# A change to a kernel

A Trainium2 kernel in raw Bass. Each change is traced through the code before it is run; then its result is given, and at the end why.

## The inputs

From the reference program:

~~~python
D_MODEL = 1024
BATCH = 1
SEQ = 512
DEPTH = 1
NSA_HEADS = 16
NSA_KV_GROUPS = 2
NSA_HEADS_PER_GROUP = NSA_HEADS // NSA_KV_GROUPS
NSA_HEAD_DIM = 64
CMP_BLOCK = 32
CMP_STRIDE = 16
CMP_HIDDEN = 256
SLC_BLOCK = 64
SLC_TOPN = 16
WINDOW = 512
Q_BLOCK = 128
ROPE_THETA = 500000.0
ROPE_DIM = NSA_HEAD_DIM // 4
FORCED_SCORE = 1.0e4
RET_HEADS = 8
RET_KEY_DIM = 64
RET_VAL_DIM = 128
RET_CHUNK = 128
RET_ROPE_THETA = 10000.0
D_FF = 2816
EPS = 1e-6
GN_EPS = 1e-5
NEG_INF = -1e30
NSA_Q_W = NSA_HEADS * NSA_HEAD_DIM
NSA_KV_W = NSA_KV_GROUPS * NSA_HEAD_DIM
NSA_GATE_W = 3 * NSA_HEADS
RET_QK_W = RET_HEADS * RET_KEY_DIM
RET_V_W = RET_HEADS * RET_VAL_DIM
IN_WIDTHS = (NSA_Q_W, NSA_KV_W, NSA_KV_W, NSA_KV_W, NSA_KV_W, NSA_KV_W, NSA_KV_W,
             NSA_GATE_W, RET_QK_W, RET_QK_W, RET_V_W, RET_V_W, 2 * D_MODEL)
D_IN = sum(IN_WIDTHS)
CHUNK = 64
D_MIX = D_MODEL
DIFF_HEADS = 4
DIFF_QK_DIM = 64
DIFF_V_DIM = 2 * DIFF_QK_DIM
DIFF_WIDTH = DIFF_HEADS * DIFF_V_DIM
def setup_inputs(seed=0):
    out = dict(first_inputs(seed))
    for name, value in second_inputs(seed + 1).items():
        if name != "x":
            out[name + "_2"] = value
    return out
def setup_inputs(seed=0):
    import zlib
    import numpy as np
    out = dict(_drawn_inputs(seed))
    spreads = {}
    factors = {'ffn1_norm': 5.458,
     'mix_norm': 4.074,
     'cmp_pos_emb': 3.727,
     'ret_gn_gain': 8.0,
     'ffn2_norm': 7.522,
     'final_norm': 2.933,
     'rel_bias_2': 3.162,
     'ada_b_2': 4.879,
     'norm_g_2': 3.673,
     'diff_q_norm_2': 8.0,
     'diff_k_norm_2': 8.0,
     'diff_lambda_2': 5.944,
     'diff_sub_norm_2': 4.576,
     'mla_q_a_norm_2': 8.0,
     'mla_kv_a_norm_2': 8.0,
     'w_uq_2': 3.551,
     'w_uk_2': 3.914,
     'mla_q_norm_2': 8.0,
     'mla_k_norm_2': 8.0}
    for name, (base, spread) in spreads.items():
        noise = np.random.default_rng([zlib.crc32(name.encode()), seed]).standard_normal(out[name].shape)
        drawn = base * np.exp(spread * noise) if base else spread * noise
        out[name] = __import__('jax').numpy.asarray(drawn.astype(out[name].dtype))
    for name, factor in factors.items():
        out[name] = (out[name] * factor).astype(out[name].dtype)
    return out
~~~

## The kernel

This version passes the check below. Parts that the changes do not touch are left out, as marked.

~~~python
from contextlib import ExitStack
import math
import numpy as np
import concourse.bass as bass
from concourse import mybir
F32 = mybir.dt.float32
F32R = mybir.dt.float32r
BF16 = mybir.dt.bfloat16
I32 = mybir.dt.int32
ALU = mybir.AluOpType
ACT = mybir.ActivationFunctionType
AX = mybir.AxisListType.X
P = 128
S = 512
D = 1024
KD = D // P
NT = S // P
# ... lines 18 to 23 left out
HEADS = 16
# ... lines 25 to 27 left out
NCP = 32
# ... lines 29 to 34 left out
W_RQ, W_RK, W_RV, W_RG, W_GM = 1840, 2352, 2864, 3888, 4912
# ... lines 36 to 69 left out
    for half, rot, theta, cc, cs in ((8, 16, 500000.0, C_COSN, C_SINN), (32, 64, 10000.0, C_COSR, C_SINR)):
# ... lines 71 to 97 left out
def build(nc, A, out):
    ctx = ExitStack()
    with ctx:
        ctx.enter_context(nc.allow_non_contiguous_dma(reason="short vectors of one number a feature"))
        names = {}
        def sem(name):
            if name not in names:
                names[name] = ctx.enter_context(nc.semaphore(name))
            return names[name]
        base = [16512]
        def at(name, shape, dt, offset=None):
            size = int(np.prod(shape[1:])) * 4
            if offset is None:
                offset = base[0]
                base[0] += (size + 31) // 32 * 32
            assert offset + size <= 229344, (name, offset + size)
            return nc.alloc_sbuf_tensor_at(name, shape, dt, offset=offset)
# ... lines 115 to 118 left out
        h_hi = at("h_hi", [P, KD, S], F32R)
        h_lo = at("h_lo", [P, KD, S], F32R)
# ... lines 121 to 124 left out
        ARENA = base[0]
        KB = 1024
# ... lines 127 to 142 left out
        swapped = [at(f"swapped{i}", [P, S], F32, ARENA + kb * KB) for i, kb in enumerate((94, 27, 90, 32))]
# ... lines 144 to 173 left out
        pTc = at("pTc", [P, NT, 4, P], F32, N0 + 16 * KB)
        sc = [at(f"sc{i}", [P, HEADS, NCP], F32, N0 + (34 + 2 * i) * KB) for i in range(2)]
        sstat = at("sstat", [P, 3, HEADS], F32, N0 + 38 * KB)
        kct = [at(f"kct{i}", [P, GROUPS, NCP], F32, N0 + 38 * KB + 512 + 256 * i) for i in range(2)]
        Pm = [at(f"Pm{i}", [P, 2, S], F32, ARENA + (80 + 4 * i) * KB) for i in range(2)]
        PTm = [at(f"PTm{i}", [P, 2, S], F32, ARENA + (88 + 4 * i) * KB) for i in range(2)]
        rq = at("rq", [P, 4, S], F32, N0)
        rk = at("rk", [P, 4, S], F32, N0 + 8 * KB)
# ... lines 182 to 188 stand in the diff
        r_hi = at("r_hi", [P, KD, S], F32R, N0)
        r_lo = at("r_lo", [P, KD, S], F32R, N0 + 16 * KB)
        rout = at("rout", [P, S], F32, N0 + 36 * KB)
        rsil = [at(f"rsil{i}", [P, S], F32, N0 + (32, 34, 40, 42)[i] * KB) for i in range(4)]
        m_hi = at("m_hi", [P, KD, S], F32R, ARENA + 64 * KB)
        m_lo = at("m_lo", [P, KD, S], F32R, ARENA + 80 * KB)
        sg = [cst[:, C_COSN:C_COSN + S], cst[:, C_SINN:C_SINN + S]]
        mixed, mt = cst[:, C_COSR:C_COSR + S], cst[:, C_SINR:C_SINR + S]
# ... lines 197 to 250 left out
        bank = [ctx.enter_context(nc.psum_tensor(f"bank{i}", [P, S], F32)) for i in range(4)]
# ... lines 252 to 261 left out
        def stage(name, items, accs):
            first_slab[name] = len(slabs)
            first_acc[name] = n_acc[0]
            slabs.extend(items)
            n_acc[0] += accs
        def cols_slab(w, *spans, kt=KD):
            parts, c = [], 0
            for c0, c1 in spans:
                parts.append((0, kt, c, c + c1 - c0, w[:, :, c0:c1]))
                c += c1 - c0
            return (parts, kt, c)
        order = []
        def ffn_slabs(f):
            wg, wu = rows(A[f + "_w_gate"][0]), rows(A[f + "_w_up"][0])
            wd = rows(A[f + "_w_down"][0])
            for half in range(2):
# ... lines 278 to 281 left out
                stage(f"{f}_up{half}", items, 2 * HALF_F)
                items = [([(0, HALF_F, 0, P, wd[:, half * HALF_F:(half + 1) * HALF_F, m * P:(m + 1) * P])], HALF_F, P)
                         for m in range(KD)]
                stage(f"{f}_down{half}", items, KD)
        stage("xT", [], 4)
        ffn_slabs("ffn1")
        wi = rows(A["w_in"][0])
        stage("qk", [cols_slab(wi, (c, c + 256)) for c in range(0, W_KS, 256)]
# ... lines 290 to 296 stand in the diff
        for m in range(KD):
            items.append(([(0, 8, 0, P, wi[:, :, W_GM + m * P:W_GM + (m + 1) * P]),
                           (8, 16, 0, P, wna[:, :, m * P:(m + 1) * P])], 16, P))
            items.append(([(0, 8, 0, P, wi[:, :, W_GM + D + m * P:W_GM + D + (m + 1) * P]),
                           (8, 16, 0, P, wnr[:, :, m * P:(m + 1) * P])], 16, P))
        stage("merge", items, 32)
        stage("wout", [cols_slab(rows(A["w_out"][0]), (c, c + 256)) for c in range(0, D, 256)], 8)
        ffn_slabs("ffn2")
        wa, wz = rows(A["ada_w_2"][0]), rows(A["w_in_2"][0])
        stage("cq", [cols_slab(wz, (Z_CQ, Z_CKV)), cols_slab(wz, (Z_CKV, Z_KR), (Z_KR, Z_G), (Z_KR, Z_G))], 4)
        stage("dqa", [cols_slab(wz, (c, c + 256)) for c in range(Z_DQ, Z_DQ + 768, 256)], 6)
        wuq = A["w_uq_2"][0].rearrange("(k p) (h e) -> p k h e", p=P, h=4)
        stage("uq", [([(k, k + 1, 0, 512, wuq[:, k, :, 0:128]) for k in range(2)]
                      + [(k, k + 1, 512, 768, wuq[:, k, :, 128:192]) for k in range(2)], 2, 768)], 6)
        stage("dkb", [cols_slab(wz, (Z_DQ + 768, Z_DQ + 1024))], 2)
        stage("ukv", [([(0, 1, 0, 512, rows(A["w_uk_2"][0])), (1, 2, 0, 512, rows(A["w_uv_2"][0]))], 2, 512)], 8)
        stage("dv", [cols_slab(wz, (c, c + 256)) for c in range(Z_DV, Z_CQ, 256)], 8)
        stage("zg", [cols_slab(wz, (Z_G + c, Z_G + c + 256)) for c in (512, 768, 0, 256)], 8)
        wo2 = rows(A["w_out_2"][0])
        stage("wout2", [cols_slab(wo2[:, k:k + 4, :], (c, c + 512), kt=4) for c in (0, 512) for k in (4, 0)], 8)
        stage("end", [], 0)
# ... lines 318 to 320 left out
        part = lambda name, kb, dt=F32R: at(name, [P, S], dt, ARENA + kb * KB)[:, :]
        q_hi = [part(f"q_hi{h}", kb) for h, kb in enumerate((24, 40, WH, WL))]
        k_hi = [part(f"k_hi{h}", kb) for h, kb in enumerate((26, 42, WH + 2, WL + 2))]
        q_rope = [part(f"q_rope{h}", kb) for h, kb in enumerate((28, 44, WH + 4, WL + 4))]
        kp_hi = [part(f"kp_hi{h}", kb) for h, kb in enumerate((30, 56, WH + 6, WL + 6))]
        KP_AT = (48, 50, 58, 94)
        kp = [part(f"kp{h}", kb, F32) for h, kb in enumerate(KP_AT)]
        kp_lo = [part(f"kp_lo{h}", kb) for h, kb in enumerate(KP_AT)]
# ... lines 329 to 337 left out
        for s, (parts, kt, w) in enumerate(slabs):
            per_slot[s % 2] += 16 * len(parts)
            landed.append(per_slot[s % 2])
        def slab_view(buf, s):
            _, kt, w = slabs[s]
            return buf[:, 0:kt * w].rearrange("p (k w) -> p k w", k=kt)
        s_raw = [sem(f"w_landed{i}") for i in range(2)]
        s_hi, s_lo, s_used = sem("w_hi_ready"), sem("w_lo_ready"), sem("w_used")
        acc_full, acc_free = sem("acc_full"), sem("acc_free")
# ... lines 347 to 387 left out
        def _(sp):
# ... lines 389 to 404 left out
            def swap_halves(src, half, evacuated):
                r = count.get("swaps", 0)
                count["swaps"] = r + 1
                sp.wait_ge(acc_free, evacuated)
# ... lines 409 to 415 left out
            for s, (parts, kt, w) in enumerate(slabs):
# ... lines 417 to 482 left out
                for pair, at_slab in enumerate((first_slab["rv"], first_slab["rv"], first_slab["rg"], first_slab["rg"] + 1)):
# ... lines 484 to 501 left out
        def _(pool):
            def weigh(u):
                hp, t, br = UNITS[u]
                pool.wait_ge(sem("sum_ready"), attended(u))
                for i, b in enumerate(branches(br)):
                    p_, g0 = Pm[u % 2][:, 0, span(t, i)], 6 * hp + 1 + b
                    ins = pool.tensor_scalar(p_, p_, mstat[:, u % 2, 8 * i + 6:8 * i + 7], gates[:, t, g0:g0 + 1], ALU.mult, ALU.mult)
# ... lines 509 to 519 left out
        def tick(ins, name):
            ins.then_inc(sem(name), 1)
            count[name] = count.get(name, 0) + 1
            return count[name]
# ... lines 524 to 533 left out
        def _(act):
            slab_at = [0]
            def split_next():
# ... lines 537 to 544 left out
                act.activation(w_hi[s % 2][:, 0:n], w_raw[s % 2][:, 0:n], ACT.Copy).then_inc(s_hi, 1)
            def each_slab(name, tile_work, per_slab, first=0):
                a = first_acc[name]
                i = names_in_order.index(name)
                n = first_slab[names_in_order[i + 1]] - first_slab[name]
                for s in range(n):
                    if s >= first:
                        split_next()
                    for j in range(per_slab):
                        tile_work(s * per_slab + j, a + s * per_slab + j)
            nothing = lambda i, a: None
            def square(n, k):
                act.wait_ge(acc_free, first_acc[(None, "ffn1_down1", "wout", "ffn2_down1")[n]] + k + 1)
# ... lines 558 to 564 left out
                if n == 3:
                    act.activation(xg[:, k, :], x[:, k, :], ACT.Copy, scale=col[:, G_OUT + k:G_OUT + k + 1]).then_inc(sem("xg_ready"), 1)
            def high(n, k):
                act.wait_ge(acc_free, first_acc[("xT", "ffn1_down1", "wout")[n]] + k + 1)
                g = (G_F1, G_MIX, G_F2)[n] + k
                act.activation(h_hi[:, k, :], x[:, k, :], ACT.Copy, scale=col[:, g:g + 1]).then_inc(sem("h_hi_ready"), 1)
# ... lines 571 to 595 left out
            def split_h():
                for k in range(KD):
                    act.wait_ge(sem("hn_ready"), k + 1)
                    act.activation(h_hi[:, k, :], hn[k % 4][:, :], ACT.Copy).then_inc(sem("h_hi_ready"), 1)
                    if k == 3:
                        split_next()
            def norm_square(src):
# ... lines 603 to 605 left out
                tick(act.activation(nsq[q % 4][:, :], src, ACT.Square), "ssq")
            def norm_sqrt(sums, batch, parts, scale):
# ... lines 608 to 611 left out
                tick(ins, "sstd")
            act.dma_start(vrow[G_F1:G_F1 + KD, :], VECS[0][1]).then_inc(sem("f1_landed"), 16)
            act.wait_ge(sem("eps_set"), 2)
            act.activation(xstat[:, 2, 0:1], col[:, G_EPS:G_EPS + 1], ACT.Copy)
# ... lines 616 to 620 left out
            for k in range(4, KD):
                act.wait_ge(sem("x_full"), k - 3)
                act.activation(h_hi[:, k, :], bank[k][:, :], ACT.Copy, scale=col[:, G_F1 + k:G_F1 + k + 1]).then_inc(sem("h_hi_ready"), 1)
# ... lines 624 to 632 left out
            def ffn(f, n):
                def gate(i, a):
                    if f == "ffn2" and a < first_acc["ffn2_down0"]:
                        prepare(i)
                    if i % 2 == 0:
                        m = count.get("act_gate", 0)
                        act.wait_ge(acc_free, a + 1)
                        tick(act.activation(silu[m % 2][:, :], silu[m % 2][:, :], ACT.Silu), "act_gate")
                for half in range(2):
                    each_slab(f"{f}_up{half}", gate, 2, 1 - half)
# ... lines 643 to 653 left out
                    each_slab(f"{f}_down{half}", tile_done(n) if half else nothing, 1)
# ... lines 655 to 672 left out
            each_slab("qk", nothing, 2, 1)
# ... lines 674 to 677 left out
            each_slab("vg", vg, 2)
# ... lines 679 to 691 left out
            def evac(u, n, maps):
# ... lines 693 to 695 left out
                act.activation(PTm[u % 2][:, 0:maps, 0:n], turned[:, 0:maps, 0:n], ACT.Copy).then_inc(sem("pt_evac"), 1)
# ... lines 697 to 704 left out
            def evac1(u):
# ... lines 706 to 710 left out
                act.activation(pTc[:, t, :, :].rearrange("p j q -> p (j q)"), bank[4][:, :], ACT.Copy).then_inc(sem("pt_evac"), 1)
# ... lines 712 to 719 left out
            each_slab("rqk", nothing, 2)
            def pair_moments(p):
                act.wait_ge(sem("r_pv"), 4 * p + 4)
                for h in (2 * p, 2 * p + 1):
                    act.activation(rv[:, :, h * P:(h + 1) * P], bank[6 + h % 2][:, :].rearrange("p (t n) -> p t n", t=NT), ACT.Square)
                for h in (2 * p, 2 * p + 1):
                    act.activation(ro[:, h, :], bank[6 + h % 2][:, :], ACT.Copy).then_inc(sem("r_o"), 1)
            def value_rows(i, a):
                s, t = i // 4, i % 4
                act.wait_ge(acc_full, a + 1)
# ... lines 730 to 749 stand in the diff
            rg(RH, first_acc["merge"])
            def merge(i, a):
                if i % 2 == 0:
                    j = i // 2
                    act.wait_ge(acc_free, a + 1)
                    act.activation(sg[j % 2], sg[j % 2], ACT.Sigmoid).then_inc(sem("sg_ready"), 1)
            each_slab("merge", merge, 2)
            each_slab("wout", tile_done(2), 2)
# ... lines 758 to 761 left out
            def bias_out(t):
# ... lines 763 to 765 left out
                act.activation(bout[t % 2][:, :], bank[6 + t % 2][:, :], ACT.Copy, scale=1.0 / SCALE).then_inc(sem("bias_out"), 1)
# ... lines 767 to 780 left out
            def latent_squares(i, a):
                if i == 0:
                    act.wait_ge(acc_free, cq0 + 3)
# ... lines 784 to 792 left out
                if i == 4:
                    act.wait_ge(acc_free, dq0 + 4)
# ... lines 795 to 797 left out
            def key_squares(i, a):
                if i == 0:
                    act.wait_ge(acc_free, dq0 + 6)
# ... lines 801 to 804 left out
            def query_squares(i, a):
                if i == 0:
                    act.wait_ge(acc_free, uq0 + 4)
# ... lines 808 to 810 left out
            def rest_squares(i, a):
                if i == 0:
                    bias_out(14)
                    bias_out(15)
                    act.wait_ge(acc_free, dkb0 + 2)
# ... lines 816 to 820 left out
                if i == 7:
                    act.wait_ge(acc_free, ukv0 + 4)
                    for h in (0, 2, 1, 3):
                        norm_square(kn[:, h, :])
            def high_parts(h):
# ... lines 826 to 828 left out
                act.activation(q_hi[h], qm[:, h, :], ACT.Copy).then_inc(sem("head_hi"), 1)
                act.activation(k_hi[h], kn[:, h, :], ACT.Copy).then_inc(sem("head_hi"), 1)
                act.activation(q_rope[h][own, :], qm[own, 4 + h // 2, :], ACT.Copy).then_inc(sem("head_hi"), 1)
                act.activation(kp_hi[h], kp[h], ACT.Copy).then_inc(sem("head_hi"), 1)
            def diff_values(i, a):
# ... lines 834 to 839 left out
                act.wait_ge(acc_free, a)
                s, t = i // 4, i % 4
                act.activation(dv[:, t, s * 256:(s + 1) * 256], bank[a % 4][:, 0:256], ACT.Copy, scale=col[:, G_RST + t:G_RST + t + 1]).then_inc(acc_free, 1)
# ... lines 843 to 848 left out
            each_slab("cq", latent, 2, 1)
            each_slab("dqa", latent_squares, 2)
            each_slab("uq", key_squares, 6)
            each_slab("dkb", query_squares, 2)
            each_slab("ukv", rest_squares, 8)
            each_slab("dv", diff_values, 4)
            def head_out(i):
                act.wait_ge(sem("pv_done"), attended(U0 - 1) + 4 * i + 4)
                act.activation((latent_out + diff_out)[i], bank[6 + i % 2][:, :], ACT.Copy).then_inc(sem("o_free"), 1)
            def weigh_second_map(v):
# ... lines 859 to 861 left out
                act.activation(p1, p1, ACT.Copy, scale=mstat[:, u % 2, 7:8]).then_inc(sem("map1_ready"), 1)
# ... lines 863 to 877 left out
            def zg(i, a):
                if i == 0:
                    norm_sqrt(26, 2, slice(0, P), 1.0 / 128)
                act.wait_ge(acc_free, a + 1)
                act.activation(gate_out[i % 2][:, :], gate_out[i % 2][:, :], ACT.Silu).then_inc(sem("zg_ready"), 1)
                for b in range(2 * i, min(2 * i + 2, N_ROWS)):
                    dst = osb[:, b // 2, b % 2 * 512:b % 2 * 512 + 512]
                    act.wait_ge(sem("row_full"), b + 1)
                    act.activation(dst, row_bank(b)[:, :], ACT.Copy).then_inc(sem("row_out"), 1)
            each_slab("zg", zg, 2)
            each_slab("wout2", nothing, 2)
        @block.tensor
        def _(pe):
            slab_at, acc_at = [0], [0]
            def use_slab():
                s = slab_at[0]
                slab_at[0] += 1
                pe.wait_ge(s_lo, s + 1)
                return slab_view(w_hi[s % 2], s), slab_view(w_lo[s % 2], s)
            def open_acc():
                a = acc_at[0]
                if a >= 4:
                    pe.wait_ge(acc_free, a - 3)
                return bank[a % 4]
            def close_acc(ins):
                ins.then_inc(acc_full, 1)
                acc_at[0] += 1
            def mm3(o, l, r, first, last):
                pe.matmul(o, l[0], r[0], start=first, stop=False)
                pe.matmul(o, l[0], r[1], start=False, stop=False)
                return pe.matmul(o, l[1], r[0], start=False, stop=last)
            def feature_tile(wh, wl, k0, kt, cols, src, width=P, ready=None, between=None, steps=None):
                o = open_acc()
                for k in range(kt):
                    if steps:
                        steps(k)
                    if between and k == (kt + 1) // 2:
# ... lines 915 to 917 left out
                    ins = mm3(o[0:width, :], (wh[:, k0 + k, cols], wl[:, k0 + k, cols]), (src[0][:, k, :], src[1][:, k, :]),
                              k == 0, k == kt - 1)
                close_acc(ins)
            def first_tiles(wh, wl, places, src, ready, between=None):
                o = [open_acc()]
                a = acc_at[0] + 1
                pe.wait_ge(acc_free, a - 3)
                o.append(bank[a % 4])
                for k in range(KD):
# ... lines 927 to 929 left out
                    for i, (k0, cols) in enumerate(places):
                        ins = mm3(o[i][:, :], (wh[:, k0 + k, cols], wl[:, k0 + k, cols]), (src[0][:, k, :], src[1][:, k, :]),
                                  k == 0, k == KD - 1)
                        if k == KD - 1:
                            close_acc(ins)
            def token_tile(wh, wl, kt, src, t, n, k0=0):
                o = open_acc()
                for k in range(kt):
                    ins = mm3(o[:, 0:n], (src[0][:, k, t * P:(t + 1) * P], src[1][:, k, t * P:(t + 1) * P]),
                              (wh[:, k0 + k, 0:n], wl[:, k0 + k, 0:n]), k == 0, k == kt - 1)
                close_acc(ins)
# ... lines 941 to 950 left out
            def norm_sum(weights, quarter, start, stop, again=False):
# ... lines 952 to 955 left out
                if not again:
                    tick(ins, "smm")
            def widen(batch, quarter, row, n=1):
# ... lines 959 to 965 left out
                if n == 1:
                    c = 32 * (quarter % 2) + row
                    tick(pe.matmul(wide_bank(j)[:, :], pick[:, c:c + 1].to_broadcast([P, P]), rs_rows[quarter // 2][:, :], start=True, stop=True), "wide_full")
                    return
                for i in range(2):
                    c = 32 * quarter + row + i
                    ins = pe.matmul(wide_bank(j)[64 * i:64 * i + 64, :], ident[r, c:c + 1].to_broadcast([32, 64]), rs[r, :], start=True, stop=True)
                tick(ins, "wide_full")
# ... lines 974 to 976 left out
            for k in range(KD):
# ... lines 978 to 984 left out
                if k < 4:
                    close_acc(ins)
                else:
                    ins.then_inc(sem("x_full"), 1)
            def opening_tiles():
# ... lines 990 to 993 left out
                for i in range(2):
                    pe.wait_ge(acc_free, acc_at[0] + i - 3)
                    o.append(bank[(acc_at[0] + i) % 4])
                for k in range(KD):
                    pe.wait_ge(sem("h_ready"), k + 1)
                    for i in range(2):
                        pe.matmul(o[i][:, :], wh[:, KD * i + k, :], h_hi[:, k, :], start=k == 0, stop=False)
                        pe.matmul(o[i][:, :], wh[:, KD * i + k, :], h_lo[:, k, :], start=False, stop=False)
                pe.wait_ge(s_lo, 1)
                for i in range(2):
                    for k in range(KD):
                        ins = pe.matmul(o[i][:, :], wl[:, KD * i + k, :], h_hi[:, k, :], start=False, stop=k == KD - 1)
                    close_acc(ins)
            def token_std():
                pe.wait_ge(sem("x_inv"), 1)
                pe.wait_ge(sem("x_out"), 4)
                for t in range(NT):
                    ins = pe.matmul(bank[5][:, t * P:(t + 1) * P], xstat[:, 2, t:t + 1].to_broadcast([P, P]), ident, start=t == 0, stop=t == NT - 1)
                ins.then_inc(sem("nmm"), 1)
            def ffn(f, n):
                for half in range(2):
                    for m in range(HALF_F):
# ... lines 1016 to 1018 left out
                        wh, wl = use_slab()
                        if f == "ffn2" and half == 0 and m == 3:
# ... lines 1021 to 1025 left out
                            pe.matmul(bank[4][:, 4:8], ident[0:32, 31:32].to_broadcast([32, P]), rbt[:, :], start=True, stop=True).then_inc(sem("dcol_full"), 1)
                        if half == 0 and m == 0:
                            first_tiles(wh, wl, ((0, slice(0, P)), (KD, slice(0, P))), (h_hi, h_lo), ("h_ready", 8 * n))
                            big_norm(n)
                            continue
                        feature_tile(wh, wl, 0, KD, slice(0, P), (h_hi, h_lo))
# ... lines 1032 to 1035 left out
                        feature_tile(wh, wl, KD, KD, slice(0, P), (h_hi, h_lo))
# ... lines 1037 to 1042 left out
                    for m in range(KD):
                        wh, wl = use_slab()
# ... lines 1045 to 1048 left out
            for i in range(6):
                wh, wl = use_slab()
                if i == 0:
                    first_tiles(wh, wl, ((0, slice(0, P)), (0, slice(P, 2 * P))), (h_hi, h_lo), ("h_ready", 8))
                    big_norm(1)
                    continue
                for j in range(2):
                    feature_tile(wh, wl, 0, KD, slice(j * P, (j + 1) * P), (h_hi, h_lo))
# ... lines 1057 to 1070 left out
            a0 = acc_at[0]
            for half in range(2):
                wh, wl = use_slab()
                for t in range(NT):
                    if half == 0:
                        pe.wait_ge(acc_free, a0 + t - 3)
                    tokens = slice(t * P, (t + 1) * P)
                    for k in range(4):
                        ins = mm3(bank[(a0 + t) % 4][:, 0:304], (h_hi[:, 4 * half + k, tokens], h_lo[:, 4 * half + k, tokens]),
                                  (wh[:, k, :], wl[:, k, :]), half == 0 and k == 0, half == 1 and k == 3)
                    if half:
                        close_acc(ins)
# ... lines 1083 to 1168 left out
            pe.wait_ge(acc_free, first_acc["rqk"])
# ... lines 1170 to 1193 left out
            for i in range(4):
                wh, wl = use_slab()
                for j in range(2):
                    feature_tile(wh, wl, 0, KD, slice(j * P, (j + 1) * P), (h_hi, h_lo))
            def r_scores(i):
                p, kb = i // 4, i % 4
                if i == 0:
                    pe.wait_ge(sem("rope_done"), 19)
                else:
                    pe.wait_ge(sem("r_m"), 2 * i)
                for e in range(2):
                    q = slice(64 * e, 64 * e + 64)
                    ins = pe.matmul(bank[4 + e][:, 0:S - kb * P], rk[q, p, kb * P:(kb + 1) * P], rq[q, p, kb * P:S], start=True, stop=True)
                ins.then_inc(sem("r_s"), 1)
# ... lines 1208 to 1214 stand in the diff
                    h = 2 * p + e
                    ins = pe.matmul(bank[6 + e][:, kb * P:S], rv[:, kb, h * P:(h + 1) * P], rS[2 * (i % 2) + e][:, 0:S - kb * P],
                                    start=kb == 0, stop=kb == 3)
                ins.then_inc(sem("r_pv"), 1)
            def r_step(i):
                if i < 16:
# ... lines 1221 to 1232 stand in the diff
                    r = slice(32 * (h % 4), 32 * (h % 4) + 32)
                    ins = pe.matmul(bank[4][r, :], sum_row(h // 4), rv[:, :, h * P:(h + 1) * P], start=h < 4, stop=h >= 4)
                ins.then_inc(sem("r_sums"), 1)
            def r_spread(half):
                pe.wait_ge(sem("r_inv"), 1)
                if half:
                    pe.wait_ge(sem("r_scaled"), 4)
                for q in range(4):
                    r = slice(32 * q, 32 * q + 32)
                    c = 32 * q + half
                    ins = pe.matmul(bank[4 + q][:, :], ident[r, c:c + 1].to_broadcast([32, P]), rinv[r, :], start=True, stop=True)
                ins.then_inc(sem("r_wide"), 1)
            for m in range(KD):
# ... lines 1246 to 1259 stand in the diff
                    wh, wl = use_slab()
                    feature_tile(wh, wl, 0, KD, slice(0, P), (h_hi, h_lo))
                    if m == 0 and i == 1:
                        pe.wait_ge(sem("r_ready"), 8)
                    feature_tile(wh, wl, KD, KD, slice(0, P), src)
            for s in range(4):
                wh, wl = use_slab()
# ... lines 1267 to 1274 left out
            def bias_four():
# ... lines 1276 to 1278 left out
                for _ in range(4):
# ... lines 1280 to 1286 left out
                    if g % 4 == 3:
                        for part in range(3):
                            for q in range(4):
                                b = i - 3 + q
                                ins = pe.matmul(bank[6 + t % 2][32 * q:32 * q + 32, :], step_w[3 * (b % 2) + part][:, 16 - 16 * second:48 - 16 * second],
                                                step_of(b)[:, :], start=second + part == 0, stop=second == 1 and part == 2)
                                if part == 2:
# ... lines 1294 to 1338 left out
            def widen_diff(j):
# ... lines 1340 to 1344 left out
                tick(pe.matmul(wide_bank(n)[:, :], both, rs_rows[quarter // 2][:, :], start=True, stop=True), "wide_full")
# ... lines 1346 to 1351 left out
            for s in range(5):
                wh, wl = use_slab()
                if s == 0:
                    first_tiles(wh, wl, ((0, slice(0, P)), (0, slice(P, 2 * P))), (h_hi, h_lo), ("h_ready", 24))
# ... lines 1356 to 1358 left out
                for j in range(2):
                    feature_tile(wh, wl, 0, KD, slice(j * P, (j + 1) * P), (h_hi, h_lo), between=between())
                    beside()
            pe.wait_ge(sem("c_split"), 3)
            wh, wl = use_slab()
# ... lines 1364 to 1366 left out
            wh, wl = use_slab()
            for j in range(2):
                feature_tile(wh, wl, 0, KD, slice(j * P, (j + 1) * P), (h_hi, h_lo), between=between())
                beside()
            wh, wl = use_slab()
# ... lines 1372 to 1375 left out
            for t in range(NT):
                token_tile(wh, wl, 1, cc, t, 512, 1)
                beside()
            def scores2(v):
# ... lines 1380 to 1382 left out
                if v == 0:
                    pe.wait_ge(acc_free, first_acc["zg"] - 3)
# ... lines 1385 to 1410 left out
            for s in range(2):
                wh, wl = use_slab()
                for t in range(NT):
                    if (s, t) == (1, NT - 1):
                        scores2(0)
                    token_tile(wh, wl, KD, (h_hi, h_lo), t, 256)
                    beside()
            pe.wait_ge(acc_free, first_acc["zg"])
# ... lines 1419 to 1436 left out
            for i in range(KD):
                if i % 2 == 0:
                    wh, wl = use_slab()
                feature_tile(wh, wl, 0, KD, slice(i % 2 * P, i % 2 * P + P), (h_hi, h_lo))
# ... lines 1441 to 1452 left out
            for half in range(2):
                a0 = acc_at[0]
                for part in range(2):
                    wh, wl = use_slab()
                    for t in range(NT):
                        if part == 0:
                            pe.wait_ge(acc_free, a0 + t - 3)
                        if (half, part, t) == (0, 0, 0):
                            pe.wait_ge(sem("z_ready"), 4)
                        tokens = slice(t * P, (t + 1) * P)
                        for k in range(4):
                            m = Z_ORDER[4 * part + k]
                            if (half, part, t) == (0, 1, 0):
                                pe.wait_ge(sem("z_ready"), 5 + k)
                            ins = mm3(bank[(a0 + t) % 4][:, :], (z_hi[:, m, tokens], z_lo[:, m, tokens]), (wh[:, k, :], wl[:, k, :]),
                                      part == 0 and k == 0, part == 1 and k == 3)
                        if part:
                            close_acc(ins)
        @block.vector
        def _(dve):
            def done(ins, name="dve_seq"):
                dve.wait_ge(sem(name), tick(ins, name))
            acc_at = [0]
            def take():
                a = acc_at[0]
                acc_at[0] += 1
                dve.wait_ge(acc_full, a + 1)
                return bank[a % 4]
            def free(ins, n=1):
                ins.then_inc(acc_free, n)
            freed = lambda: dve.wait_ge(acc_free, acc_at[0])
            low_at = [0]
            def weights_low(quarter=None):
                s = low_at[0]
                if s >= len(slabs):
                    return
                n = slabs[s][1] * slabs[s][2]
                dve.wait_ge(s_hi, s + 1)
                if quarter is not None and quarter < 3:
                    own = slice(quarter * n // 4, (quarter + 1) * n // 4)
                    dve.tensor_sub(w_lo[s % 2][:, own], w_raw[s % 2][:, own], w_hi[s % 2][:, own])
                    return
                low_at[0] += 1
                if quarter is not None:
                    own = slice(3 * n // 4, n)
                    dve.tensor_sub(w_lo[s % 2][:, own], w_raw[s % 2][:, own], w_hi[s % 2][:, own]).then_inc(s_lo, 1)
                    return
                dve.tensor_sub(w_lo[s % 2][:, 0:n], w_raw[s % 2][:, 0:n], w_hi[s % 2][:, 0:n]).then_inc(s_lo, 1)
# ... lines 1501 to 1619 left out
            def prepare(m):
# ... lines 1621 to 1634 left out
                if m == 2:
                    a0, a1, a2, a3 = (z[:, :] for z in ang)
# ... lines 1637 to 1677 left out
                if m == 5:
# ... lines 1679 to 1681 left out
                    done(dve.tensor_scalar(col[:, G_SUB:G_SUB + 1], col[:, G_SUB:G_SUB + 1], 1.0 - LAM_INIT, None, ALU.mult))
            step_at = [8]
            def steps(i):
# ... lines 1685 to 1687 left out
                tick(dve.tensor_scalar(step_of(i)[:, :], posb, thr[:, b:b + 1], None, ALU.is_ge), "step_ready")
# ... lines 1689 to 1693 left out
            def ffn(f, n):
                for half in range(2):
                    for m in range(HALF_F):
# ... lines 1697 to 1705 left out
                        weights_low()
# ... lines 1707 to 1710 left out
                    if f == "ffn1" and half:
                        dve.wait_ge(sem("ada_full"), 1)
                        dve.wait_ge(sem("gate_b_landed"), 32)
                        tick(dve.tensor_copy(mod_rows[0][:, :], bank[7][:, :]), "mod_rows_ready")
                        for q in (0, 32):
                            tick(dve.tensor_add(mod_rows[1][q:q + 1, :], bank[6][q:q + 1, :], gate_b[q:q + 1, :]), "mod_rows_ready")
                    for m in range(KD):
                        free(dve.scalar_tensor_tensor(x[:, m, :], take()[:, :], 0.5, x[:, m, :], ALU.mult, ALU.add))
# ... lines 1719 to 1723 left out
                        if not (f == "ffn2" and half and m == KD - 1):
                            weights_low()
# ... lines 1726 to 1738 left out
            for j in range(12):
                scale_tile((qT[:, j, :] if j < 8 else (kv_c, kv_s)[(j - 8) // 2][:, j % 2, :]))
                freed()
                if j % 2:
                    weights_low()
# ... lines 1744 to 1746 left out
                if j == 5:
                    dve.wait_ge(sem("mod_full"), 1)
                    done(dve.tensor_add(col[:, G_MOD:G_MOD + 16], bank[7][:, 32:48], col[:, G_ADAB:G_ADAB + 16]))
                    done(dve.scalar_tensor_tensor(col[:, G_MOD + 8:G_MOD + 16], col[:, G_MOD + 8:G_MOD + 16], 1.0, col[:, G_N2:G_N2 + 8], ALU.add, ALU.mult), "mod_ready")
# ... lines 1751 to 1757 left out
                if j >= 8 and j < 10:
                    i = j - 8
                    for g in range(GROUPS):
                        for odd in range(2):
                            q = slice(64 * g, 64 * g + 64)
                            tokens = kv_c[q, i, :].rearrange("p (n c two) -> p two c n", c=8, two=2)[:, odd, :, :]
                            for late in range(2):
                                blocks = T3[64 * odd:64 * odd + 64, i, 8 * late:8 * late + 8, NCP * g:NCP * g + NCMP]
                                place = posT[q, odd, 8 * late:8 * late + 8].unsqueeze(2).to_broadcast([64, 8, NCMP])
                                tick(dve.tensor_add(blocks, tokens[:, :, late:late + NCMP], place), "T3_ready")
                    if i:
                        tick(dve.memset(T3[:, :, :, NCMP:NROW:NCP], 0.0), "T3_ready")
# ... lines 1770 to 1776 left out
            weights_low()
# ... lines 1778 to 1781 left out
            def gelu_in():
# ... lines 1783 to 1785 left out
                done(dve.tensor_scalar(gl[0][:, :], gl[0][:, :], 0.044715, 1.0, ALU.mult, ALU.add))
                done(dve.tensor_mul(gl[0][:, :], gl[0][:, :], hid[:, :]), "gelu_in")
            def gelu_out():
                dve.wait_ge(sem("gelu_tanh"), 1)
                done(dve.scalar_tensor_tensor(hid[:, :], gl[1][:, :], 1.0, hid[:, :], ALU.add, ALU.mult), "hid_cmp_ready")
            def hidden_rows():
                dve.wait_ge(sem("hidT_full"), 1)
                for i in range(2):
                    turned = bank[7][:, 256:512].rearrange("p (c i g n) -> p c i g n", c=2, i=2, g=2)[:, :, i, :, 0:NCMP]
                    done(dve.tensor_scalar(hidT[:, :, i, :, 0:NCMP], turned, 0.5, None, ALU.mult), "dve_seq" if i else "hidT_ready")
# ... lines 1796 to 1804 left out
            def compressed_rope():
                ends = [cst[:, c + 31:c + S:16].unsqueeze(1).to_broadcast([P, GROUPS, NCMP]) for c in (C_COSN, C_SINN)]
# ... lines 1807 to 1814 left out
            def cmp_peaks(u, t):
                n = 8 * t + 8
                s_ = sc[t % 2][:, :, 0:n]
                add = cst[:, C_CADD + t * NCP:C_CADD + t * NCP + n].unsqueeze(1).to_broadcast([P, HEADS, n])
# ... lines 1819 to 1821 left out
                done(dve.tensor_add(s_, bank[2 * (u % 2)][:, :].rearrange("p (h n) -> p h n", h=HEADS)[:, :, 0:n], add))
                done(dve.reduce_max(sstat[:, 0, :], s_, AX))
                done(dve.tensor_sub(s_, s_, sstat[:, 0, :].unsqueeze(2).to_broadcast([P, HEADS, n])), "cmp_in")
            def cmp_weigh(u, t):
# ... lines 1826 to 1828 left out
                if t == 0:
                    done(dve.tensor_mul(s_, s_, cst[:, C_CM01:C_CM01 + n].unsqueeze(1).to_broadcast([P, HEADS, n])))
# ... lines 1831 to 1835 left out
                done(dve.tensor_mul(s_, s_, sstat[:, 2, :].unsqueeze(2).to_broadcast([P, HEADS, n])), "cmp_p")
            def neg_scores(u, i, n, add, scale, j=0):
                s_, m = score_bank(u)[i][:, j * n:j * n + n], 8 * j + 2 + i
                return dve.tensor_tensor_reduce(s_, s_, add, -scale, 3.0e38, ALU.add, ALU.min, mstat[:, u % 2, m:m + 1])
            def peaks(u):
# ... lines 1841 to 1856 left out
                tick(ins, "nm_ready")
            def sums(u, maps):
# ... lines 1859 to 1861 left out
                tick(dve.reciprocal(stat[:, :, 6:6 + maps], stat[:, :, 4:4 + maps]), "sum_ready")
# ... lines 1863 to 1867 left out
            def weigh_second(u):
                hp, t, br = UNITS[u]
                dve.wait_ge(sem("sum_ready"), attended(u))
                for i, b in enumerate(branches(br)):
                    p_, g1 = Pm[u % 2][:, 1, span(t, i)], 6 * hp + 4 + b
                    ins = dve.tensor_scalar(p_, p_, mstat[:, u % 2, 8 * i + 7:8 * i + 8], gates[:, t, g1:g1 + 1], ALU.mult, ALU.mult)
                tick(ins, "p1_ready")
# ... lines 1875 to 1914 left out
            weights_low()
            cosR, sinR = cst[:, C_COSR:C_COSR + S], cst[:, C_SINR:C_SINR + S]
            def rope_r(j):
                r = (rq, rk)[j // 4][:, j % 4, :]
                rope(r, cosR, sinR, [(r, (0, P))])
            for j in range(8):
                scale_tile((rq, rk)[j // 4][:, j % 4, :])
                freed()
                if j % 2:
                    weights_low()
                if j:
                    rope_r(j - 1)
# ... lines 1927 to 1935 stand in the diff
                dve.wait_ge(sem("r_s"), i + 1)
                if i >= 2:
                    dve.wait_ge(sem("r_pv"), i - 1)
                for e in range(2):
                    d = (2 * p + e) % 4
# ... lines 1941 to 1954 stand in the diff
                    h = 4 * half + q
                    dve.wait_ge(sem("r_o"), h + 1)
                    done(dve.scalar_tensor_tensor(ro[:, h, :], ro[:, h, :], col[:, G_GN + h:G_GN + h + 1], bank[4 + q][:, :], ALU.mult, ALU.mult), "r_scaled")
            def gated(m):
                dve.wait_ge(sem("rg_ready"), m + 1)
                done(dve.tensor_mul(rout[:, :], ro[:, m, :], rsil[m % 4][:, :]))
# ... lines 1961 to 1981 stand in the diff
            for m in range(KD):
                scale_tile(sg[0])
                b = take()
                dve.wait_ge(sem("sg_ready"), 2 * m + 1)
                free(dve.tensor_mul(mixed, sg[0], b[:, :]))
                weights_low()
                scale_tile(sg[1])
                b = take()
# ... lines 1990 to 1995 left out
                weights_low()
            for m in range(KD):
                free(dve.tensor_add(x[:, m, :], take()[:, :], x[:, m, :]))
                tile_done(2, m)
                if m % 2:
                    weights_low()
# ... lines 2002 to 2007 left out
            def spread(what, i):
                if what == "k":
                    j = count.get("wide_used", 0)
                    dve.wait_ge(sem("wide_full"), j + 1)
                    done(dve.scalar_tensor_tensor(kp[i], ckr[:, 1, :], col[:, G_KP:G_KP + 1], wide_bank(j)[:, :], ALU.mult, ALU.mult))
# ... lines 2013 to 2017 left out
            def low_part(h, i):
# ... lines 2019 to 2028 left out
                tick(ins, "head_split")
            def evacuate(dst, t=None):
# ... lines 2031 to 2034 left out
                if t is not None:
                    acc_at[0] += 1
# ... lines 2037 to 2063 left out
                if slot == 27:
                    dve.wait_ge(sem("sign_ready"), 64)
                    for t in range(NT):
                        done(dve.tensor_scalar(hidden[t], posb, lim[:, t:t + 1], NEG, ALU.is_ge, ALU.mult), "hidden_ready" if t == 3 else "dve_seq")
# ... lines 2068 to 2075 left out
                if slot in (1, 3, 5, 7, 9, 15, 17, 25):
                    weights_low()
# ... lines 2078 to 2097 left out
            def peaks2(v):
# ... lines 2099 to 2102 left out
                add = hidden[t] if kind else bias[:, t, :]
                dve.wait_ge(sem("s_full"), u + 1)
                ins = neg_scores(u, 0, S, add, (SCALE, MLA_SCALE)[kind])
                if UNITS2[v - 1][0] == 0 and v >= 16:
                    lam_sums(v - 1)
                if kind == 0:
                    ins = neg_scores(u, 1, S, add, SCALE)
                tick(ins, "nm_ready")
            def lam_sums(v):
# ... lines 2112 to 2114 left out
                tick(dve.tensor_scalar(mstat[:, u % 2, 7:8], mstat[:, u % 2, 7:8], neglam, None, ALU.mult), "sum_ready")
            def weigh2(v):
# ... lines 2117 to 2119 left out
                if kind == 0:
                    dve.wait_ge(sem("map1_ready"), v - 15)
                    tick(dve.scalar_tensor_tensor(p0, p0, mstat[:, u % 2, 6:7], Pm[u % 2][:, 1, :], ALU.mult, ALU.add), "p_ready")
# ... lines 2123 to 2125 left out
                tick(dve.tensor_scalar(p0, p0, mstat[:, u % 2, 6:7], None, ALU.mult), "p_ready")
            peaks2(0)
            peaks2(1)
            for v in range(len(UNITS2)):
# ... lines 2130 to 2139 left out
                if v == 7:
                    for i in range(2):
                        done(dve.tensor_copy(pick_wide[:, i, :, :], pick[:, 32 * i:32 * i + 4].unsqueeze(2).to_broadcast([P, 4, 64])), "pick_spread")
                if 8 <= v < 12:
                    weights_low(v - 8)
            weights_low()
            scale_tile(gate_out[0][:, :])
            inverse(4)
            for i, m in enumerate(Z_ORDER):
# ... lines 2149 to 2158 left out
                if i % 2:
                    weights_low()
            freed()
            for i in range(2 * NT):
# ... lines 2163 to 2170 left out
                if i in (1, 3):
                    weights_low()
# ... lines 2173 to 2191 left out
~~~

## The check

Each version is built for the chip and then run in the instruction-level simulator with its race detector on. The run must end, and the outputs must be finite and agree with the reference within bounds. A version can fail by a data race, a semaphore race, a deadlock, NaN or inf, wrong values, a read of memory that it has not written, or a refusal by the build. The simulator fills memory that was never written with NaN and refuses most reads of bytes that still belong to an earlier tile.

## Change 1, to the kernel above

~~~diff
--- before.py
+++ after.py
@@ -182,7 +182,7 @@
         rv = at("rv", [P, NT, 1024], F32, N0 + 16 * KB)
         dec = [at(f"dec{i}", [P, S], F32, N0 + (40 + 2 * i) * KB)[:, :] for i in range(2)] + [cst[:, C_COSN:C_COSN + S], cst[:, C_SINN:C_SINN + S]]
         rS = [at(f"rS{i}", [P, S], F32, N0 + (44, 46, 36, 38)[i] * KB) for i in range(4)]
-        rsum = at("rsum", [P, NT, 2], F32, ARENA + 98 * KB)
+        rsum = at("rsum", [P, NT, 4], F32, ARENA + 98 * KB)
         rstd = at("rstd", [P, S], F32, N0 + 38 * KB)
         rinv = at("rinv", [P, S], F32, N0 + 44 * KB)
         ro = at("ro", [P, RH, S], F32, ARENA + 80 * KB)
@@ -290,7 +290,7 @@
               + [cols_slab(wi, (W_KS, W_VS), (W_KW, W_VW))], 12)
         stage("vg", [cols_slab(wi[:, 4 * i:4 * i + 4, :], (W_VS, W_KW), (W_VW, W_RQ), kt=4) for i in range(2)], 4)
         stage("rqk", [cols_slab(wi, (c, c + 256)) for c in range(W_RQ, W_RV, 256)], 8)
-        stage("rv", [cols_slab(wi, (c, c + 256)) for c in range(W_RV, W_RG, 256)], 16)
+        stage("rv", [cols_slab(wi[:, k:k + 4, :], (c, c + 512), kt=4) for c in (W_RV, W_RV + 512) for k in (0, 4)], 8)
         stage("rg", [cols_slab(wi, (c, c + 256)) for c in range(W_RG, W_GM, 256)], 8)
         wna, wnr = rows(A["w_branch_nsa"][0]), rows(A["w_branch_ret"][0])
         items = []
@@ -730,20 +730,20 @@
                 act.wait_ge(acc_free, a)
                 if s:
                     act.wait_ge(sem("rv_ready"), i - 3)
-                for e in range(2):
-                    ins = act.activation(rv[:, t, s * 256 + e * P:s * 256 + e * P + P], bank[a % 4][:, e * P:e * P + P], ACT.Copy,
+                for e in range(4):
+                    ins = act.activation(rv[:, t, s * 512 + e * P:s * 512 + e * P + P], bank[a % 4][:, e * P:e * P + P], ACT.Copy,
                                          scale=col[:, G_RST + t:G_RST + t + 1], accum_out=rsum[:, t, e:e + 1])
                 ins.then_inc(acc_free, 1)
-                if s >= 2 and t == 0:
-                    pair_moments(s - 2)
-            each_slab("rv", value_rows, 4)
+                if i == 4:
+                    pair_moments(0)
+            each_slab("rv", value_rows, 2)
             def rg(i, a):
-                if i < 2:
-                    pair_moments(2 + i)
+                if i < 3:
+                    pair_moments(1 + i)
                 if i:
                     act.wait_ge(acc_free, a)
                     act.activation(rsil[(i - 1) % 4][:, :], rsil[(i - 1) % 4][:, :], ACT.Silu).then_inc(sem("rg_ready"), 1)
-                if i == 1:
+                if i == 2:
                     act.wait_ge(sem("r_sums"), 1)
                     act.activation(rstd[:, :], bank[4][:, :], ACT.Sqrt, bias=col[:, G_GNEPS:G_GNEPS + 1], scale=1.0 / P).then_inc(sem("r_std"), 1)
             each_slab("rg", rg, 2)
@@ -1208,7 +1208,7 @@
             def r_values(i):
                 p, kb = i // 4, i % 4
                 pe.wait_ge(sem("r_m"), 2 * i + 2)
-                pe.wait_ge(sem("rv_ready"), i + 1)
+                pe.wait_ge(sem("rv_ready"), p // 2 * NT + kb + 1)
                 if kb == 0 and p:
                     pe.wait_ge(sem("r_o"), 2 * p)
                 for e in range(2):
@@ -1221,12 +1221,21 @@
                     r_scores(i)
                 if i:
                     r_values(i - 1)
-            for s in range(4):
-                wh, wl = use_slab()
-                for t in range(NT):
-                    token_tile(wh, wl, KD, (h_hi, h_lo), t, 256)
-                    if s:
-                        r_step(4 * s - 4 + t)
+            for half in range(2):
+                a0 = acc_at[0]
+                for part in range(2):
+                    wh, wl = use_slab()
+                    for t in range(NT):
+                        if part == 0:
+                            pe.wait_ge(acc_free, a0 + t - 3)
+                        tokens = slice(t * P, (t + 1) * P)
+                        for k in range(4):
+                            ins = mm3(bank[(a0 + t) % 4][:, :], (h_hi[:, 4 * part + k, tokens], h_lo[:, 4 * part + k, tokens]),
+                                      (wh[:, k, :], wl[:, k, :]), part + k == 0, part * k == 3)
+                        if part:
+                            close_acc(ins)
+                        if half:
+                            r_step(4 * part + t)
             def r_sums():
                 pe.wait_ge(sem("r_o"), RH)
                 for h in range(RH):
@@ -1246,14 +1255,14 @@
                 if m % 2 == 0:
                     wh, wl = use_slab()
                 def beside_gate(k):
-                    if m == 0 and k % 2 == 0:
-                        r_step(12 + k // 2)
-                    if (m, k) == (1, 0):
+                    if m < 2 and k % 2 == 0:
+                        r_step(8 + 4 * m + k // 2)
+                    if (m, k) == (2, 0):
                         r_step(16)
-                    if (m, k) == (1, 5):
+                    if (m, k) == (2, 5):
                         r_sums()
-                    if (m, k) in ((2, 6), (3, 6)):
-                        r_spread(m - 2)
+                    if (m, k) in ((3, 6), (4, 6)):
+                        r_spread(m - 3)
                 feature_tile(wh, wl, 0, KD, slice(m % 2 * P, m % 2 * P + P), (h_hi, h_lo), steps=beside_gate)
             for m in range(KD):
                 for i, src in enumerate(((a_hi, a_lo), (r_hi, r_lo))):
@@ -1927,9 +1936,9 @@
             def centre(i):
                 s, t = i // 4, i % 4
                 acc_at[0] += 1
-                v = rv[:, t, s * 256:(s + 1) * 256].rearrange("p (e n) -> p e n", e=2)
+                v = rv[:, t, s * 512:(s + 1) * 512].rearrange("p (e n) -> p e n", e=4)
                 freed()
-                tick(dve.scalar_tensor_tensor(v, rsum[:, t, :].unsqueeze(2).to_broadcast([P, 2, P]), -1.0 / P, v, ALU.mult, ALU.add), "rv_ready")
+                tick(dve.scalar_tensor_tensor(v, rsum[:, t, :].unsqueeze(2).to_broadcast([P, 4, P]), -1.0 / P, v, ALU.mult, ALU.add), "rv_ready")
             def decays(i):
                 p, kb = i // 4, i % 4
                 n = S - kb * P
@@ -1941,14 +1950,17 @@
                     if kb == 0:
                         dve.wait_ge(sem(f"dec_landed{d}"), 16 * (p // 2 + 1))
                     tick(dve.tensor_mul(rS[2 * (i % 2) + e][:, 0:n], bank[4 + e][:, 0:n], dec[d][:, 0:n]), "r_m")
-            for i in range(16):
+            rope_r(7)
+            weights_low()
+            for i in range(8):
                 centre(i)
-                if i == 0:
-                    rope_r(7)
+                if i in (1, 3, 5):
+                    weights_low()
+                if i == 3:
+                    for j in range(4):
+                        decays(j)
                 if i >= 4:
-                    decays(i - 4)
-                if i % 4 == 3:
-                    weights_low()
+                    decays(i)
             def spread_scale(half):
                 dve.wait_ge(sem("r_wide"), half + 1)
                 for q in range(4):
@@ -1961,21 +1973,21 @@
                 done(dve.tensor_copy(r_hi[:, m, :], rout[:, :]))
                 done(dve.tensor_sub(r_lo[:, m, :], rout[:, :], r_hi[:, m, :]), "r_ready")
             for m in range(KD):
-                if m == 0:
-                    for i in range(12, 16):
+                if m < 2:
+                    for i in range(8 + 4 * m, 12 + 4 * m):
                         decays(i)
-                if m == 1:
+                if m == 2:
                     dve.wait_ge(sem("r_std"), 1)
                     done(dve.reciprocal(rinv[:, :], rstd[:, :]), "r_inv")
                 scale_tile(rsil[m % 4][:, :])
                 if m % 2:
                     weights_low()
-                if m == 2:
+                if m == 3:
                     spread_scale(0)
                 if m in (3, 4, 5):
                     gated(2 * m - 6)
                     gated(2 * m - 5)
-                if m == 3:
+                if m == 4:
                     spread_scale(1)
                 if m >= 6:
                     gated(m)
~~~

### Trace

1. Hunks in order.
 - `rsum` becomes [P, NT, 4], 64 bytes a partition at ARENA + 98 KB.
 - Stage `rv`: four slabs of 4 k-rows by 512 columns, 8 accumulators instead of 16.
 - ACT `value_rows`: four heads an accumulator, `pair_moments(0)` at i == 4, two work items a slab; `rg` takes `pair_moments(1..3)` and the `rstd` Sqrt at i == 2.
 - PE `r_values`: new `rv_ready` threshold.
 - PE `rv` loop: k split in two parts over four banks, `r_step` 0..7 in the second half.
 - PE `beside_gate`: `r_step` 8..16, sums and spreads shifted one tile.
 - DVE `centre`, the `rv` loop and the `rg` loop: shifted alike.

2. Shapes. A slab was 8·256 = 2048 elements and is now 4·512 = 2048, so the slots fit. Slab order is (cols 0, k 0), (cols 0, k 4), (cols 512, k 0), (cols 512, k 4); PE uses `h_hi[:, 4 * part + k, tokens]`, which matches. Start is `part + k == 0`; stop is `part * k == 3`, true only at part 1, k 3. Each of the four open groups has its own bank, so no `first_mm` clears another group's bits, as the Trainium skill's PSUM page requires. `rsum` grows 32 bytes; the printed buffers leave it clear (`ro` ends at 96 KB).

3. Does ACT starve PE? `value_rows(0)` waits on `acc_full`, which closes only in part 1 and needs slab 1 split by ACT. If `each_slab` split slab s at step s, slab 1 would be split after `value_rows(1)`, a deadlock. The body of `split_next` and the first split calls are left out. The end of the kernel gives evidence: `wout2` needs two low slabs before its first close, DVE has only two calls inside `wout2` and four in `zg`, so two `zg` slabs are low before `scale_tile(gate_out[0])`. That second `weights_low()` needs zg slab 1 split, while ACT `zg(0)` waits on `acc_free` from that later scale. The passing code can run only if ACT splits one slab ahead. With that lead, step 0 of `rv` splits slab 1 before `value_rows(0)`.

4. DVE weight calls. Does the added `weights_low()` fit? Four calls remain: one before `centre(0)`, then i = 1, 3, 5. With one slab low on entry these yield slabs 1, 2, 3 and rg 0. Slab 1 comes before the first close needs it. Slab 3 at i = 3 needs slab 1's slot, finished when accumulator 3 closes; ACT splits it at step 2, after `value_rows(3)`, which depends on no decay. Rg 0 at i = 5 needs slab 2, used in part 0 of half 1; decays 0..3 have already run, so PE has got through `r_step(3)`. Were DVE two slabs ahead instead, the i = 3 call would be rg 0 and would stand before decays(0), which PE needs at `r_step(1)`: a hang. The placement of the added call and the entry count in the old loop (slab 0 only needed at i = 0, next at i = 3) fit the lead of one, though the exact count rests on left-out lines.

5. First half 1 trips. PE t = 0: `r_step(0)` gives r_s 1 after `rope_done` 19 (`rope_r(7)` is now earlier on DVE). t = 1: `r_scores(1)` waits r_m 2 from decays(0) at DVE i = 3; `r_values(0)` waits `rv_ready` 1. decays(2) waits r_s 3 and r_pv 1; decays(3) waits r_s 4, all from part 0. Part 1, t = 0 closes accumulator 4, then `r_scores(4)` waits r_m 8 and `r_values(3)` waits `rv_ready` 4, both met.

6. ACT at i = 4 evacuates, then `pair_moments(0)` waits r_pv 4, given by `r_values(3)`. Its squares overwrite heads 0, 1 of `rv`, read and done. `r_values(4)` waits r_o 2 before writing banks 6, 7. `r_step(5)` needs r_m 10, from decays(4), which follows centre(4). The chain continues to decays(7) with r_s 8.

7. Threshold `p // 2 * NT + kb + 1`: p = 0, 1 ask 1..4, p = 2, 3 ask 5..8. Centre index is s·4 + t with s holding four heads, so pairs 0, 1 lie in s = 0. `value_rows(4)` rewrites `rsum[:, 0]` only after `rv_ready` 1. The eight ticks suffice.

8. Stage `rg`. m = 0 runs `r_step` 8..11: `r_values(8)` waits r_o 4, from ACT `rg(0)` with r_pv 8, given by `r_step(8)`. m = 1 runs 12..15: `r_values(12)` waits r_o 6, from `rg(1)`, r_pv 12. `rg(1)` then waits `acc_free` for tile 0, which DVE frees after decays 8..11; those need r_s 12, issued at m = 0, k = 6. m = 2, k = 0 issues `r_values(15)`; `rg(2)` finishes r_o 8; k = 5 does `r_sums`; ACT gives r_std; DVE reads it at m = 2 before `scale_tile`. No cycle appears.

9. Overlaps. `rsil[2]` shares N0 + 40 KB with `dec[0]`, but DVE scales it at m = 2, after decays(15). `rstd` and `rinv` lie on `rS[3]` and `rS[0]`, last read by `r_values` before r_o 8. `rout` lies on `rS[2]`, written from m = 3. `r_lo` lies on `rv`, last read by `r_sums`, and `gated` starts after r_std. `ro` head 7 lies on `swapped[0]`, read well before `pair_moments(3)`.

10. Spreads. `r_spread(0)` at (3, 6) waits r_inv; DVE `spread_scale(0)` at m = 3 comes before `gated(0)`, `gated(1)`. At m = 4, gated 2, 3 then `spread_scale(1)`; gated 4, 5 follow at m = 5. `rsil[0]` is rewritten at m = 4 after `gated(0)`, and `rsil[2]` at m = 6 after `gated(2)`. `rg_ready` counts 2, 4, 6 come from `rg(2)`, `rg(4)`, `rg(6)`, whose `acc_free` waits are on tiles already scaled.

11. Weighing. The `dec` loads keep their places in the slab stream; their waits are left out, but pair 0's reads end at DVE i = 3 and pair 1's at i = 7, before pairs 2 and 3 need new tables. The riskiest new access is ACT's `value_rows(0)` waiting on a close that needs slab 1; the split lead shown at `zg` and the added `weights_low()` close it. The forecast is a pass, with a slab-lead deadlock as the main residue.

Verdict before the run: it passes the check (chance of passing: 77 in 100).

### Result

The version deadlocked.

~~~text
DeadlockException: Deadlock detected!
simulate(): machine quiescent with 14 timeline(s) still parked — deadlock:
  Core 0: ACT waits for PE, PE waits for DVE, DVE waits for ACT.
  Core 0: ACT is stuck at I-1897 (EventSemaphore, just before kernel.py:734): acc_full (Sem105) is 92 and must be >= 93. PE I-6795 (Matmult, kernel.py:908) would add 1, but comes 50 instructions after I-6737, where PE is stuck; 161 more instructions would add to it.
  Core 0: PE is stuck at I-6737 (Matmult, kernel.py:1206): r_m (Sem131) is 0 and must be >= 2. DVE I-13526 (TensorTensor, kernel.py:1952) would add 1, but comes 2 instructions after I-13523, where DVE is stuck; 31 more instructions would add to it.
  Core 0: DVE is stuck at I-13523 (TensorTensor, kernel.py:1509): w_hi_ready (Sem102) is 54 and must be >= 55. ACT I-1916 (Activation, kernel.py:545) would add 1, but comes 15 instructions after I-1897, where ACT is stuck; 79 more instructions would add to it.
  Core 0: SP is stuck at I-647 (DMACopy, kernel.py:390): r_m (Sem131) is 0 and must be >= 8. DVE I-13526 (TensorTensor, kernel.py:1952) would add 1, but comes 2 instructions after I-13523, where DVE is stuck; 31 more instructions would add to it.
  Core 0: PL is stuck at I-1127 (EventSemaphore, just before kernel.py:518): hidden_ready (Sem146) is 0 and must be >= 1. DVE I-14871 (TensorScalarPtr, kernel.py:2079) would
~~~

## Trying a fix

Step 4 named this hang, then rejected it. `w_hi_ready` 54 against 55 shows the i == 3 `weights_low()` asking for rg slab 0, ahead of decays(0), hence `r_m` 0. Accumulator 92 is i == 4. The last two calls must follow decays(5) and decays(7).

~~~diff
--- before.py
+++ after.py
@@ -1955,6 +1955,4 @@
             for i in range(8):
                 centre(i)
-                if i in (1, 3, 5):
-                    weights_low()
                 if i == 3:
                     for j in range(4):
@@ -1962,4 +1960,6 @@
                 if i >= 4:
                     decays(i)
+                if i in (1, 5, 7):
+                    weights_low()
             def spread_scale(half):
                 dve.wait_ge(sem("r_wide"), half + 1)
~~~

Decays 0..3 now release PE to close accumulators 92 and 93, so ACT can split rg slab 0 for the call at i = 5. Rg slab 1 follows decays(7), whose `r_m` count 16 likely gates its load. Four calls remain, so later slab counts hold. The risk is a left-out reuse wait or a later race in the shifted `rg` stage; a pass is more likely. Chance of passing: 78 in 100.

The patched version passed the check.

The pass confirms the call order, but not that the last two calls "must follow decays(5) and decays(7)". Slab 54's split waits for accumulator 93, which needs only `decays(3)`. By the printed waits slab 55's needs `decays(5)`; a load gated by `r_m` 16 is a guess at left-out lines. The patch cures the cycle (not run on a chip) and only starts two rg low parts later.

## Why change 1 failed

Each queue runs in order, so a call that waits for ACT may not stand ahead of the work that lets ACT reach the split. The rule follows from the code; the Trainium skill's page on hangs lists unsatisfiable waits, so a chip would likely hang too. Before the change the call at i = 3 took slab 52, split after four evacuations that needed no `r_step`, and the next followed `decays(3)`.

The trace in hindsight. Step 4 went wrong at "With one slab low on entry these yield slabs 1, 2, 3 and rg 0." The four calls are in fact for slabs 2, 3, rg 0 and rg 1. The step described the true outcome and set it aside because the added call's placement and the old loop's entry count "fit the lead of one". The first uses the change's own correctness as evidence, and the second fits a lead of two as well.

Step 3 had already found that two `zg` slabs are low before DVE takes the first `zg` tile. The printed `rg`, `merge` and `wout` loops make as many calls as they have slabs, so they leave the lead unchanged. The stages between `wout` and `zg` are partly left out, so this proves nothing about `rv`, but it made two a count to test. One slab of lead belongs to ACT's splits, not to DVE's low parts.

Step 5's "decays(0) at DVE i = 3" is reached only if the call before it returns, which rested on step 4's count. The patched version keeps `decays(0)` there and moves the blocking call behind it. Step 11 also errs in saying that the added `weights_low()` closes the risk at `value_rows(0)`: `rv` slab 1 was already counted in the two slabs on entry, and the added call takes slab 2. The "No cycle appears" of step 8 speaks of a stage that the failing version never reached.

To carry over. When a change moves a weight-split call ahead of work another engine needs, number the slab that call takes from the lead on entry, and find which evacuation ACT must finish before splitting it. A lead inferred because it makes the changed code work is not evidence.
